# A change to a kernel

A Trainium2 kernel in raw Bass. Each change is traced through the code before it is run; then its result is given, and at the end why.

## The inputs

From the reference program:

~~~python
D_MODEL = 1024
BATCH = 1
SEQ = 512
DEPTH = 1
HEAD_DIM = 64
FOX_HEADS = 6
FOX_WIDTH = FOX_HEADS * HEAD_DIM
POOL_GROUPS = 4
POOL_GROUP_DIM = 64
POOL_WINDOWS = (2, 4, 8, 16)
POOL_WIDTH = POOL_GROUPS * POOL_GROUP_DIM
NSA_HEADS = 6
NSA_KV_HEADS = 2
NSA_REP = NSA_HEADS // NSA_KV_HEADS
NSA_WIDTH = NSA_HEADS * HEAD_DIM
KV_WIDTH = NSA_KV_HEADS * HEAD_DIM
N_BRANCH = 3
CMP_LEN = 32
CMP_STRIDE = 16
CMP_HIDDEN = 256
SEL_BLOCK = 64
SEL_TOPN = 16
WINDOW = 512
FORCE_SCORE = 1.0e4
Q_BLOCK = 128
MIX_WIDTH = FOX_WIDTH + POOL_WIDTH + NSA_WIDTH
IN_SPLITS = (FOX_WIDTH, FOX_WIDTH, FOX_WIDTH, FOX_HEADS, POOL_WIDTH, NSA_WIDTH,
             KV_WIDTH, KV_WIDTH, KV_WIDTH, KV_WIDTH, KV_WIDTH, KV_WIDTH, NSA_HEADS * N_BRANCH)
IN_WIDTH = 3 * FOX_WIDTH + FOX_HEADS + POOL_WIDTH + NSA_WIDTH + 6 * KV_WIDTH + NSA_HEADS * N_BRANCH
MEM_LEN = 256
MEM_HEADS = 4
MEM_HEAD_DIM = D_MODEL // MEM_HEADS
N_GROUPS = 4
EXPERTS_PER_GROUP = 4
FINE_TOP_K = 2
EXPERT_FF = 512
~~~

The reference program's inputs, by name, type and shape:

~~~text
x: float32 [1, 512, 1024]
mem: float32 [1, 256, 1024]
mix_norm_g: float32 [1, 1024]
w_in: float32 [1, 1024, 2584]
fox_forget_b: float32 [1, 6]
pool_w: float32 [1, 4, 64, 64]
pool_scale: float32 [1, 256]
cmp_pe_k: float32 [1, 32, 64]
cmp_pe_v: float32 [1, 32, 64]
cmp_w1_k: float32 [1, 2048, 256]
cmp_w2_k: float32 [1, 256, 64]
cmp_w1_v: float32 [1, 2048, 256]
cmp_w2_v: float32 [1, 256, 64]
nsa_gate_b: float32 [1, 18]
w_out: float32 [1, 1024, 1024]
xattn_norm_g: float32 [1, 1024]
mem_norm_g: float32 [1, 1024]
xattn_wq: float32 [1, 1024, 1024]
xattn_wk: float32 [1, 1024, 1024]
xattn_wv: float32 [1, 1024, 1024]
xattn_wo: float32 [1, 1024, 1024]
ffn_norm_g: float32 [1, 1024]
router_coarse_w: float32 [1, 1024, 4]
router_coarse_b: float32 [1, 4]
router_fine_w: float32 [1, 1024, 16]
router_fine_b: float32 [1, 16]
exp_w_gate: float32 [1, 16, 1024, 512]
exp_w_up: float32 [1, 16, 1024, 512]
exp_w_down: float32 [1, 16, 512, 1024]
final_norm_g: float32 [1024]
~~~

## The kernel

This version passes the check below. Parts that the changes do not touch are left out, as marked.

~~~python
import concourse.bass as bass
from concourse import mybir
from contextlib import ExitStack
F32 = mybir.dt.float32
F32R = mybir.dt.float32r
BF16 = mybir.dt.bfloat16
I32 = mybir.dt.int32
ALU = mybir.AluOpType
ACT = mybir.ActivationFunctionType
AX = mybir.AxisListType
P = 128
D = 1024
KD = D // P
T = 512
NT = T // P
DH = 64
FOX_H = 6
NSA_H = 6
NSA_G = 2
NSA_R = NSA_H // NSA_G
FOX_W = FOX_H * DH
POOL_W = 256
# ... lines 23 to 25 left out
SMALL_W = FOX_H + 3 * NSA_H
CMP_LEN, CMP_STRIDE = 32, 16
N_CMP = T // CMP_STRIDE - 1
CMP_PAD = 32
CMP_HID = 256
MEM = 256
MT = MEM // P
MEM_H = 4
NEXP = 16
NGRP = 4
# ... lines 36 to 39 left out
ROUT_W = NGRP + NEXP
PIECE = 2048
RAW = 3
CPART = 1024
SPLIT = 2
MRAW, MSPLIT = 6, 3
# ... lines 46 to 52 stand in the diff
    names = ["fq", "fk", "fv", "ff", "pool", "nq", "kcm", "vcm", "ksl", "vsl", "kwn", "vwn", "gate"]
    widths = [FOX_W, FOX_W, FOX_W, FOX_H, POOL_W, NSA_W] + [KV_W] * 6 + [3 * NSA_H]
# ... lines 55 to 59 left out
def build(nc, A, C, out):
    O = offsets()
    with ExitStack() as ctx:
        def sb(name, shape, dt=F32):
            return ctx.enter_context(nc.sbuf_tensor(name, shape, dt))
        def sem(name):
            return ctx.enter_context(nc.semaphore(name))
        def dram(name, shape, dt=F32):
# ... lines 68 to 71 left out
        with nc.sbuf_tensor("ahi", [P, KD, T], F32R) as ahi, nc.sbuf_tensor("alo", [P, KD, T], F32R) as alo:
# ... lines 73 to 79 left out
        with nc.sbuf_tensor("cw_hi", [P, CPART], F32R) as cw_hi, nc.sbuf_tensor("cw_lo", [P, CPART], F32R) as cw_lo:
            pass
        gbc = sb("gbc", [P, D])
        tok = sb("tok", [P, 4, D])
# ... lines 84 to 93 stand in the diff
        gT = sb("gT", [P, 2, 2, 2 * N_CMP])
        pcon = sb("pcon", [P, 2, 17])
        pscale_t = sb("pscale_t", [P, 2])
        bias24 = sb("bias24", [P, SMALL_W])
        rbias = sb("rbias", [P, ROUT_W])
        half = sb("half", [P, 1])
        stat = sb("stat", [P, 3, 20])
# ... lines 101 to 115 left out
        ps = [ctx.enter_context(nc.psum_tensor(f"ps{i}", [P, 512], F32)) for i in range(8)]
# ... lines 117 to 143 left out
        X, at = carve(0, NT, D)
# ... lines 145 to 150 left out
        H3, at = carve(NT * D + KD * (T + MEM), NT, D)
# ... lines 152 to 155 left out
        KG = [tok[:, 2 + b, :].rearrange("p (g t) -> p g t", g=NSA_G) for b in range(2)]
        Pr = [work[:, 512 * b:512 * b + 512] for b in range(3)] + [tok[:, 0, 0:512]]
        PTr = [work[:, 1536 + 512 * b:2048 + 512 * b] for b in range(2)] + [tok[:, 0, 512:1024]]
        tri = work[:, 0:T]
        vwT = tok[:, 3, 0:T]
        cw_raw = tok[:, 1, :]
# ... lines 162 to 169 stand in the diff
        Ub, Sa, Sb = (work[:, UW * b:UW * (b + 1)] for b in range(3))
        pooled = work[:, 3 * UW:3 * UW + 2 * T].rearrange("p (f t) -> p f t", f=2)
        identb, maskb, maskc, sut, ones = (bfc[:, P * b:P * (b + 1)] for b in range(5))
        invw, corr, pscale = pcon[:, :, 0:1], pcon[:, :, 1:17], pscale_t[:, :].unsqueeze(2)
# ... lines 174 to 190 left out
        win, wout = A["w_in"][0], A["w_out"][0]
# ... lines 192 to 194 left out
        KEY = {}
# ... lines 196 to 200 left out
        def two(key, w, c0, eng="act"):
# ... lines 202 to 219 left out
        def quarter(key, w, b, tiles, eng):
            src = w[512 * (b % 2):512 * (b % 2 + 1), 512 * (b // 2):512 * (b // 2 + 1)]
# ... lines 222 to 233 left out
        ND = len(pieces)
        NMP = ND + 4
        ORDER = sorted(KEY, key=KEY.get)
        of_piece = [[g for g, x in enumerate(groups) if x[0] == n] for n in range(ND)]
# ... lines 238 to 260 left out
        def moe_full(m):
            i = m % RING
            if i < RAW:
                return raw_full[(ND + i) % RAW], raw_need[ND - RAW + i] + 16 * (m // RING + 1)
            return rawx_full[i - RAW], 16 * (m // RING + 1)
        def moe_split(m):
            i = m % MSPLIT
# ... lines 268 to 274 stand in the diff
        UN = []
        for i in range(NT):
            UN += [(i, "c", g, 0) for g in range(NSA_G)] + [(i, "f", h, i + 1) for h in range(FOX_H)]
            UN += [(i, b, h, i + 1) for h in range(NSA_H) for b in "sw"]
        UX = [(i, "x", h, MT) for i in range(NT) for h in range(MEM_H)]
# ... lines 280 to 313 left out
        PA = Phase("A", UN, 0)
        PX = Phase("X", UX, 72)
# ... lines 316 to 320 left out
        evac = {"act": sem("evac_act"), "dve": sem("evac_dve")}
        ident_in = sem("ident_in")
        const_in = sem("const_in")
        const2_in = sem("const2_in")
        small_in = sem("small_in")
# ... lines 326 to 333 left out
        h_done = sem("h_done")
        ntp_done = sem("ntp_done")
        ntp_hi = sem("ntp_hi")
        ntp_lo = sem("ntp_lo")
        half_set = sem("half_set")
        bf_done = sem("bf_done")
        sm_hi = sem("sm_hi")
        sm_lo = sem("sm_lo")
        smallT_mm = sem("smallT_mm")
        zT_done = sem("zT_done")
        rows_zero = sem("rows_zero")
        small_mm = sem("small_mm")
# ... lines 346 to 381 left out
        x_in = [sem(f"x_in{t}") for t in range(NT)]
        dch = sem("dve_chain")
# ... lines 384 to 389 stand in the diff
        onehot_done = sem("onehot_done")
# ... lines 391 to 415 left out
        NX, NM, N2, N3, N4 = 0, NT, NT + MT, 2 * NT + MT, 3 * NT + MT
        block = ctx.enter_context(nc.Block())
        def wait_consumed(eng, n):
            eng.wait_ge(grp_done, of_piece[n][-1] + 1)
        @block.sync
        def _(sp):
            def load_piece(n):
                if n >= RAW:
                    sp.wait_ge(lo_done, n - RAW + 1)
                for c0, src in pieces[n]:
                    w = src.shape[2]
                    dst = raw[:, n % RAW, :].rearrange("p (k n) -> p k n", k=src.shape[1])[:, :, c0:c0 + w]
                    sp.dma_start(dst, src).then_inc(raw_full[n % RAW], 16)
            x_t = A["x"][0].rearrange("(t p) d -> t p d", p=P)
            m_t = A["mem"][0].rearrange("(t p) d -> t p d", p=P)
            sp.dma_start(X[:, 0, :], x_t[0]).then_inc(x_first[0], 16)
            sp.dma_start(gbc[:, :], A["mix_norm_g"].to_broadcast([P, D])).then_inc(gain_full, 16)
            load_piece(0)
            for t in range(1, NT):
                sp.dma_start(X[:, t, :], x_t[t]).then_inc(x_first[t], 16)
            load_piece(1)
# ... lines 437 to 445 stand in the diff
                else:
                    sp.wait_ge(ntp_done, 2 * NT)
# ... lines 448 to 453 stand in the diff
                    sp.wait_ge(cum_done, 2)
# ... lines 455 to 460 left out
            sp.wait_ge(PA.scores_done, PA.sidx[last_fox] + 1)
            for t in range(NT):
                sp.dma_start(X[:, t, :], x_t[t]).then_inc(x_in[t], 16)
            load_piece(KEY["out2"])
            sp.wait_ge(PA.pv_done, len(UN))
# ... lines 466 to 470 left out
            def load_expert(w, e, half_, m):
                src = w[bass.ds(e, 1), :, :].rearrange("e (p k) f -> p (e k f)", p=P)
                src = src[:, PIECE * half_:PIECE * (half_ + 1)]
                sp.dma_start(moe_raw(m), src).then_inc(moe_full(m)[0], 16)
            for m, (w, e) in enumerate(((wg, 0), (wg, 0), (wu, 0), (wu, 0), (wg, 1), (wg, 1))):
                if m < RAW:
                    sp.wait_ge(lo_done, ND + m - RAW + 1)
                else:
                    sp.wait_ge(grp_done, of_piece[KEY["xo0"]][0] + 1)
                load_expert(w, e, m % 2, m)
            for t in range(NT):
                sp.wait_ge(evac["dve"], evacs(of_piece[ND - 1][t], "dve"))
                sp.dma_start(xod[t * P:(t + 1) * P, :], X[:, t, :]).then_inc(xo_out, 16)
                sp.wait_ge(h_done, N3 + t + 1)
# ... lines 485 to 493 stand in the diff
                sp.wait_ge(h3_out[t], 16)
# ... lines 495 to 499 left out
            def load_turn(j, m0, loads):
                for i, (w, e) in enumerate(loads):
                    sp.wait_ge(lo_done, 6 * (j - 2) + (ND + i + 1))
# ... lines 503 to 525 left out
        def _(pool):
# ... lines 527 to 530 left out
            def rms(q):
# ... lines 532 to 535 left out
                pool.tensor_tensor(stat[:, 2, q:q + 1], stat[:, 1, q:q + 1], half[:, :], ALU.pow).then_inc(rms_done, 1)
            for q in range(NT):
                rms(q)
            pool.dma_start(tri, C["tri"]).then_inc(const_in, 16)
            pool.dma_start(bias24[:, 0:FOX_H], A["fox_forget_b"].to_broadcast([P, FOX_H])).then_inc(const_in, 16)
# ... lines 541 to 546 stand in the diff
            for kv, c in enumerate("kv"):
                pool.dma_start(w2[:, kv, :, :], A[f"cmp_w2_{c}"][0].rearrange("(k p) n -> p k n", p=P))\
                    .then_inc(const2_in, 16)
            pool.wait_ge(pad_done, 1)
            for g in range(4):
                lo = DH * (g % 2)
                pool.dma_start(wpool[lo:lo + DH, g // 2, lo:lo + DH], A["pool_w"][0, g]).then_inc(const2_in, 16)
            pool.dma_start(tabs[:, :], C["tabs"]).then_inc(const2_in, 16)
            pool.dma_start(rbias[:, 0:NGRP], A["router_coarse_b"].to_broadcast([P, NGRP])).then_inc(const2_in, 16)
            pool.dma_start(rbias[:, NGRP:], A["router_fine_b"].to_broadcast([P, NEXP])).then_inc(const2_in, 16)
            pool.wait_ge(h_done, NT)
# ... lines 558 to 582 left out
            def add():
# ... lines 584 to 622 left out
        def _(act):
            a = nc.scalar
            chain = [0]
            def link(ins):
                chain[0] += 1
                ins.then_inc(ach, 1)
                act.wait_ge(ach, chain[0])
            act.dma_start(ident[:, :], C["ident"]).then_inc(ident_in, 16)
            g_x, g_m, g_f, g_o = (A[n] for n in ("xattn_norm_g", "mem_norm_g", "ffn_norm_g", "final_norm_g"))
            def split(n):
# ... lines 633 to 635 left out
                a.activation(whi[:, n % SPLIT, :], raw[:, n % RAW, :], ACT.Copy).then_inc(hi_done, 1)
            def split_expert(m, h=None):
                full, need = moe_full(m)
                act.wait_ge(full, need if h is None else 16 * h + need)
# ... lines 640 to 652 stand in the diff
                for b in range(2):
                    act.wait_ge(ntp_done, 2 * q + b + 1)
                    src = ps[4 + 2 * (q % 2) + b][:, :].rearrange("p (k t) -> p k t", k=4)
                    a.activation(dst[:, 4 * b:4 * b + 4, t * P:(t + 1) * P], src, ACT.Copy).then_inc(ntp_hi, 1)
            def part_hi(i):
                if i == 0:
                    act.wait_ge(h_done, NX + NT)
                act.wait_ge(cw_in, 16 * (i + 1))
                act.wait_ge(cw_used, i)
                a.activation(cw_hi[:, :], cw_raw, ACT.Copy).then_inc(cw_hi_done, 1)
# ... lines 663 to 670 left out
            def evacuate(n):
                key = ORDER[n]
                for g in of_piece[n]:
                    _, kind, idx, c0, w, eng = groups[g]
                    if eng != "act":
                        continue
                    act.wait_ge(grp_done, g + 1)
                    b = ps[bank_of[g]]
                    if key == "fq0":
                        ins = heads_out(Qf, 2 * idx, b, DH ** -0.5)
                    elif key == "fk0":
                        ins = heads_out(Kf, 2 * idx, b, 1.0)
                    elif key in ("fq1", "fk1"):
                        kv = key == "fk1"
                        if idx == 0:
                            ins = heads_out(Kf if kv else Qf, 4, b, 1.0 if kv else DH ** -0.5)
                        else:
                            ins = compress_in(int(kv), b)
                    elif key == "nq0":
                        ins = heads_out(Qn, 2 * idx, b, DH ** -0.5)
                    elif key == "nq1":
                        ins = heads_out(Qn, 4, b, DH ** -0.5) if idx == 0 else heads_out(Ks, 0, b, 1.0)
                    elif key == "fv0":
                        ins = a.activation(Vf[:, idx, 0:256], b[:, 0:256], ACT.Copy)
                    elif key == "fv1":
                        a.activation(Vf[:, idx, 256:384], b[:, 0:P], ACT.Copy)
                        ins = a.activation(Vs[:, idx, :], b[:, P:2 * P], ACT.Copy)
                    elif key == "win":
                        ins = heads_out(Kw, 0, b, 1.0) if idx else a.activation(vwT, b[:, :], ACT.Copy)
                    elif key[:2] == "mk":
                        ins = a.activation(KTm[:, 2 * int(key[2]) + idx, :], b[:, 0:MEM], ACT.Copy)
                    elif key[:2] == "mv":
                        c = 512 * (int(key[2]) // 2)
                        ins = a.activation(Vm[:, idx, c:c + 512], b[:, :], ACT.Copy)
                    else:
                        assert key[:2] == "xq"
                        ins = a.activation(QTx[:, 2 * int(key[2]) + idx, :], b[:, :], ACT.Copy,
                                           scale=(D // MEM_H) ** -0.5)
                    ins.then_inc(evac["act"], 1)
                    i = part_after.get((key, idx), NPART) + 1
                    if i < NPART:
                        part_hi(i)
            def split_after(n):
                if n + SPLIT < ND:
                    split(n + SPLIT)
                else:
                    split_expert(n + SPLIT - ND)
# ... lines 718 to 729 left out
            norm_hi(NX + 1, ahi, 1)
            square_x(3)
            norm_hi(NX + 2, ahi, 2)
# ... lines 733 to 741 stand in the diff
            part_hi(0)
# ... lines 743 to 748 stand in the diff
            act.wait_ge(zexp_done, 1)
            a.activation(zz[:, 3, :, 0:FOX_H], zz[:, 2, :, 0:FOX_H], ACT.Ln, bias=1.0).then_inc(zexp_done, 1)
            dense(4)
            act.wait_ge(cum_mm, 1)
            a.activation(cumr[:, 0, :], ps[5][0:FOX_H, :], ACT.Copy).then_inc(cum_done, 1)
            a.activation(cumr[:, 1, :], ps[5][0:FOX_H, :], ACT.Copy, scale=-1.0).then_inc(cum_done, 1)
            for n in range(4, KEY["out0"]):
# ... lines 756 to 758 left out
                if key in ("fk0", "nq1"):
# ... lines 760 to 762 left out
                    a.activation(gsum[:, kv, :], ps[6 + kv][64:64 + NB, 0:CMP_HID], ACT.Copy).then_inc(gpart_done, 1)
# ... lines 764 to 786 left out
            def attention(ph):
                for k in range(ph.steps):
# ... lines 789 to 798 left out
                    if ph.has(u):
                        i, kind, h, nb = ph.units[u]
                        act.wait_ge(ph.tp_done, u + 1)
                        if u >= len(PTr):
                            act.wait_ge(ph.pv_done, u - len(PTr) + 1)
                        rows_, w = (NSA_R * CMP_PAD, P) if kind == "c" else (P, P * nb)
                        a.activation(PTr[u % len(PTr)][0:rows_, 0:w], ps[3 + u % 2][0:rows_, 0:w], ACT.Copy)\
                            .then_inc(ph.pt_done, 1)
                    for r, i, fb in ph.rounds(k):
                        act.wait_ge(ph.ot_done, r + 1)
# ... lines 809 to 817 stand in the diff
            for t in range(MT):
                q = NM + t
                act.wait_ge(mem_in[t], 16)
                act.wait_ge(PA.ot_done, 2 * NT)
# ... lines 822 to 825 left out
            act.wait_ge(h_done, NM + MT)
            act.dma_start(gbc[:, :], g_x.to_broadcast([P, D])).then_inc(gain_full, 16)
            dense(KEY["out2"])
            dense(KEY["out3"])
            for t in range(NT):
                act.wait_ge(evac["dve"], evacs(of_piece[KEY["out3"]][t], "dve"))
# ... lines 832 to 836 left out
            act.wait_ge(h_done, N3)
            act.dma_start(gbc[:, :], g_f.to_broadcast([P, D])).then_inc(gain_full, 16)
            for n in range(KEY["mv0"], KEY["xo0"]):
                dense(n)
            attention(PX)
            for n in range(KEY["xo0"], ND):
                dense(n)
# ... lines 844 to 857 stand in the diff
            a.activation(R[:, 96:112], R[:, 80:96], ACT.Exp).then_inc(r_exp, 1)
            act.wait_ge(r_step, 2)
            a.activation(R[:, 392:396], R[:, 388:392], ACT.Exp).then_inc(r_exp, 1)
            def xg_hi_out(n):
                for b in range(2):
                    act.wait_ge(xg_tp, n + b + 1)
                    a.activation(xghi[:, 4 * b:4 * b + 4, :], ps[2 + b][:, 0:4 * CHUNK].rearrange("p (k t) -> p k t", k=4),
                                 ACT.Copy).then_inc(xg_hi, 1)
# ... lines 866 to 869 left out
            def he_hi_out(n):
                act.wait_ge(he_tp, n)
                a.activation(hehi, ps[6][:, 0:KF * CHUNK].rearrange("p (k t) -> p k t", k=KF), ACT.Copy).then_inc(he_hi, 1)
# ... lines 873 to 876 left out
            split_expert(2)
            xg_hi_out(0)
            split_expert(3)
# ... lines 880 to 888 stand in the diff
                at, j = MRAW * r, 2 * h + (1 + r)
                base = RING * h + (at + 4)
                split_expert(at + 7, h)
                split_expert(at + 8, h)
# ... lines 893 to 919 left out
        def _(dve):
# ... lines 921 to 926 left out
            def link(ins):
                dve.wait_ge(dch, mark(ins))
            link(v.memset(wpool[:, :, :], 0.0))
            for kv in range(2):
# ... lines 931 to 936 stand in the diff
                                ALU.subtract).then_inc(lo_done, 1)
            def split_expert(m, h=None):
                n = ND + m + 1
                dve.wait_ge(hi_done, n if h is None else RING * h + n)
                hi, lo = moe_split(m)
                v.tensor_tensor(lo, moe_raw(m), hi.bitcast(F32), ALU.subtract).then_inc(lo_done, 1)
# ... lines 943 to 950 stand in the diff
                if N3 <= q < N4:
                    dst, src, gain = dst.rearrange("t (k q) -> t q k", k=KD), by_lane(src), by_lane(gain)
                v.scalar_tensor_tensor(dst, src, stat[:, 2, q:q + 1], gain, ALU.mult, ALU.mult).then_inc(h_done, 1)
            def norm_lo(q, dst, hi, t):
                for b in range(2):
                    dve.wait_ge(ntp_hi, 2 * q + b + 1)
                    src = ps[4 + 2 * (q % 2) + b][:, :].rearrange("p (k t) -> p k t", k=4)
                    sl = (slice(None), slice(4 * b, 4 * b + 4), slice(t * P, (t + 1) * P))
                    v.tensor_tensor(dst[sl], src, hi[sl].bitcast(F32), ALU.subtract).then_inc(ntp_lo, 1)
            def part_lo(i):
                dve.wait_ge(cw_hi_done, i + 1)
                v.tensor_tensor(cw_lo[:, :], cw_raw, cw_hi[:, :].bitcast(F32), ALU.subtract).then_inc(cw_lo_done, 1)
            def pool_tile(f, bank):
                v.tensor_copy(Ub[:, 16:UW], bank[:, :]).then_inc(evac["dve"], 1)
                dve.wait_ge(evac["dve"], f + 1)
                lo_w = POOL_WINDOWS[2 * f]
                src, dst = Ub, Sa
                width = 1
                spans = {}
                while width < POOL_WINDOWS[2 * f + 1]:
# ... lines 971 to 975 left out
                    src, dst = dst, (Sb if dst is Sa else Sa)
# ... lines 977 to 987 left out
            def compress_blocks(kv):
# ... lines 989 to 993 left out
                for g in range(NSA_G):
                    src = KG[kv][:, g, :]
# ... lines 996 to 1006 left out
            def evacuate(n, only=range(NT)):
                key = ORDER[n]
                for g in of_piece[n]:
                    _, kind, idx, c0, w, eng = groups[g]
                    if idx not in only:
                        continue
                    if eng != "dve":
                        continue
                    dve.wait_ge(grp_done, g + 1)
                    b = ps[bank_of[g]]
                    if key == "pool":
                        pool_tile(idx, b)
                    else:
                        c = 512 * (int(key[-1]) // 2)
                        if key == "out1":
                            dve.wait_ge(x_in[idx], 16)
                        v.tensor_tensor(X[:, idx, c:c + 512], b[:, :], X[:, idx, c:c + 512], ALU.add)\
                            .then_inc(evac["dve"], 1)
            def split_after(n):
                if n + SPLIT < ND:
                    split(n + SPLIT)
                else:
                    split_expert(n + SPLIT - ND)
# ... lines 1030 to 1035 left out
            for t in range(NT):
                norm(NX + t, X[:, t, :], tok[:, t, :])
                norm_lo(NX + t, alo, ahi, t)
                if t == 0:
# ... lines 1040 to 1058 stand in the diff
                bb = bias24[:, :].unsqueeze(1).to_broadcast([P, NT, SMALL_W])
                link(v.tensor_tensor(zz[:, 0, :, :], z4, bb, ALU.add))
                link(v.tensor_scalar(zz[:, 1, :, :], zz[:, 0, :, :], -1.0, None, ALU.mult))
# ... lines 1062 to 1069 left out
            dve.wait_ge(const2_in, 16 * N_CONST2)
# ... lines 1071 to 1122 left out
            def attention(ph):
                marks = {}
                for k in range(ph.steps):
# ... lines 1126 to 1139 left out
                    if ph.has(u):
# ... lines 1141 to 1147 left out
                        if kind == "c":
                            w = NSA_R * DH
                            c0 = FOX_W + POOL_W + h * w
# ... lines 1151 to 1156 left out
                        else:
                            c0 = FOX_W + POOL_W + h * DH
                            dve.wait_ge(dch, marks[("g", u)])
                            dve.wait_ge(ph.o_done, u)
                            v.scalar_tensor_tensor(ot[:, c0:c0 + DH], b[:, 0:DH], coef[:, c:c + 1], ot[:, c0:c0 + DH],
                                                   ALU.mult, ALU.add).then_inc(ph.o_done, 1)
                    u = k - 1
                    if ph.score(u) and ph.units[u][1] in "sw":
# ... lines 1165 to 1168 left out
                        marks[("g", u)] = mark(v.tensor_tensor(coef[:, c:c + 1], rden[:, c:c + 1], gate, ALU.mult))
                    for r, i, fb in ph.rounds(k):
                        dve.wait_ge(ph.ot_hi, r + 1)
# ... lines 1172 to 1180 stand in the diff
                norm(NM + t, tok[:, t, :])
            dense(KEY["out1"])
            for t in range(MT):
                norm_lo(NM + t, memlo, memhi, t)
# ... lines 1185 to 1195 left out
            attention(PX)
            v.memset(tok[:, 0, :], 0.0).then_inc(zero_done, 1)
# ... lines 1198 to 1222 stand in the diff
            bc4 = [P, NT, 4]
            v.tensor_tensor(sh, Lc, cm.to_broadcast(bc4), ALU.subtract).then_inc(r_step, 1)
            def first_max(src, at, top):
# ... lines 1226 to 1251 left out
            v.tensor_tensor(ohb, R[:, 400:464], R[:, 464:528], ALU.add).then_inc(onehot_done, 1)
# ... lines 1253 to 1264 left out
            link(v.tensor_copy(rank, ps[1][:, 0:NT * NEXP].rearrange("p (t e) -> p t e", t=NT)))
            link(v.tensor_copy(cnt, ps[2][:, 0:NEXP]))
# ... lines 1267 to 1272 stand in the diff
            link(v.tensor_copy(R[:, 620:636], nov[0]))
            cur = 0
# ... lines 1275 to 1308 left out
            for b in range(2):
                m = slice(NT * b, NT * (b + 1))
                v.tensor_tensor(B[:, m, 0, :], B[:, m, 2, :], tokid.unsqueeze(2).to_broadcast([P, NT, NLIST]),
                                ALU.mult).then_inc(hot_done, 1)
            v.tensor_tensor(B[:, :, 1, :], B[:, :, 2, :], R[:, 548:556].unsqueeze(2).to_broadcast(bl), ALU.mult)\
                .then_inc(hot_done, 1)
            v.tensor_tensor(at_slot, siota.unsqueeze(1).to_broadcast([P, NC, CHUNK]),
                            R[:, 1092:1100].unsqueeze(2).to_broadcast([P, NC, CHUNK]), ALU.is_equal).then_inc(hot_done, 1)
            def xg_lo_out(n):
                for b in range(2):
                    dve.wait_ge(xg_hi, n + b + 1)
# ... lines 1320 to 1325 stand in the diff
            v.scalar_tensor_tensor(ltok[0:CHUNK, :], none, dummy[0:CHUNK, :], found[:, 0:NLIST], ALU.mult, ALU.add).then_inc(list_done, 1)
            v.tensor_copy(lwt[0:CHUNK, :], found[:, NLIST:2 * NLIST]).then_inc(list_done, 1)
            split_expert(2)
# ... lines 1329 to 1344 left out
            def gated(n_silu, n_used, n_tp=None):
                dve.wait_ge(silu_done, n_silu)
                dve.wait_ge(used, n_used)
                if n_tp is not None:
                    dve.wait_ge(he_tp, n_tp)
                lanes = "s (q k) -> s q k"
                v.tensor_tensor(he.rearrange("s (k q) -> s q k", k=KF), sg.rearrange(lanes, k=KF),
                                ps[1][0:CHUNK, :].rearrange(lanes, k=KF), ALU.mult).then_inc(he_done, 1)
            def he_lo_out(n):
                dve.wait_ge(he_hi, n)
                v.tensor_tensor(helo, ps[6][:, 0:KF * CHUNK].rearrange("p (k t) -> p k t", k=KF), hehi.bitcast(F32),
# ... lines 1356 to 1366 stand in the diff
                at, j = MRAW * r, 2 * h + (1 + r)
                for m in (7, 8, 9, 10):
                    split_expert(at + m, h)
                gated(j + 1, RING * h + (at + 8), j)
# ... lines 1371 to 1386 left out
        def _(pe):
            mm = nc.tensor.matmul
            def three(out_, ahi_, alo_, bhi_, blo_, first, last):
                mm(out_, ahi_, bhi_, start=first, stop=False)
                mm(out_, ahi_, blo_, start=False, stop=False)
                return mm(out_, alo_, bhi_, start=False, stop=last)
            def part(i):
                kv, q = i // 4, i % 4
                bank = ps[6 + kv]
# ... lines 1396 to 1408 left out
            def dense(n):
# ... lines 1410 to 1414 left out
                for g in of_piece[n]:
                    _, kind, idx, c0, w, eng = groups[g]
                    if before_bank[g] is not None:
                        e = groups[before_bank[g]][5]
                        pe.wait_ge(evac[e], evacs(before_bank[g], e))
                    bank = ps[bank_of[g]]
                    if ORDER[n] in ("out0", "xo0"):
                        pe.wait_ge((PA if ORDER[n] == "out0" else PX).ot_lo, 2 * (idx + 1))
                    if kind == "H":
                        tc = slice(idx * P, (idx + 1) * P)
                        h4, l4 = (x[:, n % SPLIT, :].rearrange("p (k n) -> p k n", k=KF) for x in (whi, wlo))
                        for k in range(KF):
                            kk = KF * c0 + k
# ... lines 1428 to 1433 stand in the diff
                            wc = slice(c0, c0 + P)
                            ins = three(bank[:, 0:nt], hi[:, k, wc], lo[:, k, wc], xh[:, k, :], xl[:, k, :],
                                        k == 0, k == KD - 1)
                        else:
                            tc = slice(idx * P, (idx + 1) * P)
                            if n == 0 and k == 0:
                                pe.wait_ge(ntp_lo, 2 * (idx + 1))
# ... lines 1441 to 1447 left out
                    if (ORDER[n], idx) == ("pool", 0):
                        pe.wait_ge(gelu_done, 2)
                        for m in range(4):
                            w = 2 * N_CMP
                            ins = nc.tensor.transpose(ps[6][:, w * m:w * (m + 1)],
                                                      gtok[:, m // 2, P * (m % 2):P * (m % 2 + 1)], ident[0:w, 0:w])
# ... lines 1454 to 1460 stand in the diff
                    for m in range(4):
                        c = (4 * b + m) * P
                        ins = nc.tensor.transpose(ps[4 + 2 * (q % 2) + b][:, m * P:(m + 1) * P],
                                                  src[:, c:c + P], ident[:, :])
                    ins.then_inc(ntp_done, 1)
            pe.wait_ge(ident_in, 16)
# ... lines 1467 to 1486 stand in the diff
            pe.wait_ge(const_in, 16 * N_CONST)
            for t in range(NT):
                ins = mm(ps[5][0:FOX_H, t * P:T], zz[:, 4, t, 0:FOX_H], tri[:, 0:T - t * P],
                         start=(t == 0), stop=(t == NT - 1))
            ins.then_inc(cum_mm, 1)
            for n in range(5, KEY["out0"]):
                dense(n)
                if ORDER[n] == "pool":
                    pe.wait_ge(gT_done, 1)
                    pe.wait_ge(const2_in, 16 * N_CONST2)
# ... lines 1497 to 1505 left out
                if ORDER[n] == "fv1":
# ... lines 1507 to 1509 left out
                    for b in range(2):
# ... lines 1511 to 1514 left out
                        for r in range(NSA_R):
                            for i in range(NT):
                                c0 = w * i + CMP_PAD * r
# ... lines 1518 to 1529 left out
            def attention(ph):
                for k in range(ph.steps):
                    if ph.score(k):
                        i, kind, h, nb = ph.units[k]
                        s = ph.sidx[k]
                        bank = ps[s % 3]
# ... lines 1536 to 1549 left out
                    if ph.has(u):
                        i, kind, h, nb = ph.units[u]
                        bank = ps[3 + u % 2]
# ... lines 1553 to 1566 left out
                    if ph.has(u):
                        i, kind, h, nb = ph.units[u]
                        bank = ps[5 + u % 2]
# ... lines 1570 to 1599 left out
            pe.wait_ge(evac["dve"], evacs(of_piece[KEY["out0"]][0] - 1, "dve"))
# ... lines 1601 to 1609 left out
            pe.wait_ge(ntp_lo, 2 * (NM + MT))
# ... lines 1611 to 1613 left out
            for n in range(KEY["mv0"], KEY["xo0"]):
                if ORDER[n] == "xq0":
                    pe.wait_ge(ntp_lo, 2 * N3)
                dense(n)
            pe.wait_ge(evac["act"], evacs(of_piece[KEY["xo0"]][0] - 1, "act"))
# ... lines 1619 to 1632 stand in the diff
                for s in range(t + 1):
                    ins = mm(ps[1][:, NEXP * t:NEXP * (t + 1)], ones if s < t else sut, ohb[:, s, :],
                             start=(s == 0), stop=(s == t))
            ins.then_inc(rank_mm, 1)
# ... lines 1637 to 1642 stand in the diff
                    c = (4 * b + m) * P
                    for t in range(NT):
                        ins = mm(ps[2 + b][:, m * CHUNK:(m + 1) * CHUNK], H3[:, t, c:c + P], first_hot[:, t, :],
# ... lines 1646 to 1718 left out
_INS = ["x", "mem", "mix_norm_g", "w_in", "fox_forget_b", "pool_w", "cmp_w1_k", "cmp_w2_k", "cmp_w1_v",
# ... lines 1720 to 1748 left out
def kernel(**inputs):
# ... lines 1750 to 1757 left out
        return nc.dram_tensor(name, a.shape, mybir.dt.from_np(a.dtype), kind="ExternalInput").ap()
    A = {n: give(f"in_{n}", _np.asarray(inputs[n])) for n in _INS}
# ... lines 1760 to 1768 left out
~~~

## The check

Each version is built for the chip and then run in the instruction-level simulator with its race detector on. The run must end, and the outputs must be finite and agree with the reference within bounds. A version can fail by a data race, a semaphore race, a deadlock, NaN or inf, wrong values, a read of memory that it has not written, or a refusal by the build. The simulator fills memory that was never written with NaN and refuses most reads of bytes that still belong to an earlier tile.

## Change 1, to the kernel above

~~~diff
--- before.py
+++ after.py
@@ -46,7 +46,7 @@
 RING = 2 * MRAW
 DRING = 4
 CHUNK = 96
-N_CONST, N_CONST2 = 5, 12
+N_CONST, N_CONST2 = 6, 12
 MAXCH = NEXP + (2 * T) // CHUNK + 1
 NLIST = MAXCH + 1
 def offsets():
@@ -84,10 +84,11 @@
         work = sb("work", [P, 2624])
         ident = sb("ident", [P, P])
         bfc = sb("bfc", [P, 5 * P], BF16)
-        wsm_hi = sb("wsm_hi", [P, KD, SMALL_W], F32R)
-        wsm_lo = sb("wsm_lo", [P, KD, SMALL_W], F32R)
-        wrt_hi = sb("wrt_hi", [P, KD, ROUT_W], F32R)
-        wrt_lo = sb("wrt_lo", [P, KD, ROUT_W], F32R)
+        wsm2 = sb("wsm2", [P, KD, 2 * SMALL_W], F32R)
+        wrt2 = sb("wrt2", [P, KD, 2 * ROUT_W], F32R)
+        gf = sb("gf", [P, KD])
+        fold_s = sb("fold_s", [2 * SMALL_W, SMALL_W])
+        fold_r = sb("fold_r", [2 * ROUT_W, ROUT_W])
         w2 = sb("w2", [P, 2, 2, DH])
         pe2 = sb("pe2", [P, 2, 16])
         wpool = sb("wpool", [P, 2, P])
@@ -162,8 +163,8 @@
         gtok = work[0:2 * N_CMP, 0:2 * CMP_HID].rearrange("p (k n) -> p k n", k=2)
         wsm = work[:, 1800:1800 + KD * SMALL_W].rearrange("p (k c) -> p k c", k=KD)
         wrt = work[:, 2000:2000 + KD * ROUT_W].rearrange("p (k c) -> p k c", k=KD)
-        zT = work[0:SMALL_W, 1280:1280 + T]
-        rT = work[0:ROUT_W, 2080:2080 + T]
+        zT = work[0:2 * SMALL_W, 1280:1280 + T]
+        rT = work[0:2 * ROUT_W, 2080:2080 + T]
         UW = T + 16
         bf_stage = work[:, 640:640 + 5 * P]
         cumr = work[0:FOX_H, 1600:1600 + 2 * T].rearrange("p (b t) -> p b t", b=2)
@@ -268,7 +269,6 @@
             if i < SPLIT:
                 return whi[:, (ND + i) % SPLIT, :], wlo[:, (ND + i) % SPLIT, :]
             return s2_hi[:, :], s2_lo[:, :]
-        LATE_K = 58
         LATE_SPLITS = (KEY["win"], ND - 2, ND - 1)
         def evacs(g, eng):
             return sum(x[5] == eng for x in groups[:g + 1])
@@ -384,6 +384,9 @@
         ach = sem("act_chain")
         route_mm = sem("route_mm")
         rT_done = sem("rT_done")
+        scaled_done = sem("router_scaled")
+        fold_done = sem("fold_done")
+        router_in = sem("router_in")
         logits_done = sem("logits_done")
         r_step = sem("r_step")
         r_exp = sem("r_exp")
@@ -437,9 +440,6 @@
             load_piece(2)
             sp.dma_start(wsm[:, :, 0:FOX_H], cols(win, O["ff"], FOX_H)).then_inc(small_in, 16)
             sp.dma_start(wsm[:, :, FOX_H:SMALL_W], cols(win, O["gate"], 3 * NSA_H)).then_inc(small_in, 16)
-            for w, c0 in ((A["router_coarse_w"][0], 0), (A["router_fine_w"][0], NGRP)):
-                src = w.rearrange("(p k) n -> p k n", p=P)
-                sp.dma_start(wrt[:, :, c0:c0 + src.shape[2]], src).then_inc(small_in, 16)
             def load_part(i):
                 if i:
                     sp.wait_ge(cw_lo_done, i)
@@ -448,6 +448,10 @@
                 sp.dma_start(cw_raw.rearrange("p (j n) -> p j n", j=4), cmp_w[i // 4][i % 4]).then_inc(cw_in, 16)
             for n in range(3, KEY["out0"]):
                 load_piece(n)
+                if n == 3:
+                    for w, c0 in ((A["router_coarse_w"][0], 0), (A["router_fine_w"][0], NGRP)):
+                        src = w.rearrange("(k p) n -> p k n", p=P)
+                        sp.dma_start(wrt[:, :, c0:c0 + src.shape[2]], src).then_inc(router_in, 16)
                 for i in {4: (0,), 6: (1,), 7: (2, 3), 8: (4, 5), 9: (6, 7)}.get(n, ()):
                     load_part(i)
                 if n == 9:
@@ -485,9 +489,10 @@
                 sp.dma_start(h3d[t * P:(t + 1) * P, :], H3[:, t, :]).then_inc(h3_out[t], 16)
             sp.wait_ge(xo_out, 16 * NT)
             sp.wait_ge(h_done, N4)
+            sp.wait_ge(ntp_done, 2 * N4)
             for m in (6, 7):
                 load_expert(wu, 1, m % 2, m)
-            sp.wait_ge(route_mm, 1)
+            sp.wait_ge(route_mm, 2)
             for m in (8, 9):
                 load_expert(wd, 0, m % 2, m)
             for t in range(NT):
@@ -541,6 +546,8 @@
             pool.dma_start(bias24[:, FOX_H:], A["nsa_gate_b"].to_broadcast([P, 3 * NSA_H])).then_inc(const_in, 16)
             for kv, c in enumerate("kv"):
                 pool.dma_start(pe2[:, kv, :], A[f"pe_{c}"]).then_inc(const_in, 16)
+            pool.dma_start(gf[:, :], A["ffn_norm_g"].rearrange("a (k p) -> p (a k)", p=P),
+                           allow_slow_non_contiguous=True).then_inc(const_in, 16)
             pool.dma_start(bf_stage, C["bf"]).then_inc(const2_in, 16)
             pool.dma_start(pcon[:, :, :], C["pool"]).then_inc(const2_in, 16)
             pool.dma_start(pscale_t[:, :], A["pscale"]).then_inc(const2_in, 16)
@@ -640,13 +647,13 @@
                 if m < SPLIT:
                     wait_consumed(act, ND + m - SPLIT)
                 elif m < MSPLIT:
-                    act.wait_ge(route_mm, 1)
+                    act.wait_ge(route_mm, 2)
                 else:
                     free = m - MSPLIT + 1
                     act.wait_ge(used, free if h is None else RING * h + free)
                 a.activation(moe_split(m)[0], moe_raw(m), ACT.Copy).then_inc(hi_done, 1)
             def square(q, src, dst=None):
-                if NT <= q < N4:
+                if NT <= q < N3:
                     act.wait_ge(ntp_done, 2 * (q - 1))
                 a.activation(tok[:, 2 + q % 2, :] if dst is None else dst, src, ACT.Square, accum_out=stat[:, 0, q:q + 1]).then_inc(ss_done, 1)
             def norm_hi(q, dst, t):
@@ -733,9 +740,8 @@
             split(1)
             norm_hi(NX + 3, ahi, 3)
             dense(0)
-            act.wait_ge(small_in, 16 * 4)
-            a.activation(wsm_hi[:, :, :], wsm[:, :, :], ACT.Copy).then_inc(sm_hi, 1)
-            a.activation(wrt_hi[:, :, :], wrt[:, :, :], ACT.Copy).then_inc(sm_hi, 1)
+            act.wait_ge(small_in, 16 * 2)
+            a.activation(wsm2[:, :, 0:SMALL_W], wsm[:, :, :], ACT.Copy).then_inc(sm_hi, 1)
             dense(1)
             act.wait_ge(f_done, 1)
             a.activation(blk[0][:, :, 0:NB], Fb.rearrange("p a b c -> p a (b c)"), ACT.Copy).then_inc(fhi_done, 1)
@@ -743,6 +749,8 @@
             dense(2)
             act.wait_ge(f_done, 2)
             a.activation(blk[1][:, :, 0:NB], Fb.rearrange("p a b c -> p a (b c)"), ACT.Copy).then_inc(fhi_done, 1)
+            act.wait_ge(scaled_done, 1)
+            a.activation(wrt2[:, :, 0:ROUT_W], wrt[:, :, :], ACT.Copy).then_inc(sm_hi, 1)
             dense(3)
             act.wait_ge(z_done, 1)
             a.activation(zz[:, 2, :, :], zz[:, 1, :, :], ACT.Exp).then_inc(zexp_done, 1)
@@ -809,9 +817,8 @@
                         src = ph.ot_bank(r)[:, 0:P * len(fb)].rearrange("p (k t) -> p k t", k=len(fb))
                         a.activation(ahi[:, fb[0]:fb[0] + len(fb), i * P:(i + 1) * P], src, ACT.Copy)\
                             .then_inc(ph.ot_hi, 1)
-                    if ph is PA and k == LATE_K:
-                        split_after(KEY["win"])
             attention(PA)
+            split_after(KEY["win"])
             act.wait_ge(h_done, NM)
             act.dma_start(gbc[:, :], g_m.to_broadcast([P, D])).then_inc(gain_full, 16)
             dense(KEY["out0"])
@@ -844,14 +851,23 @@
             act.wait_ge(zero_done, 1)
             act.dma_start(h3d[T:T + P, :], tok[:, 0, :]).then_inc(zero_out, 16)
             act.dma_start(xod[T:T + P, :], tok[:, 0, :]).then_inc(zero_out, 16)
+            def square_last(t):
+                act.wait_ge(evac["dve"], evacs(of_piece[ND - 1][t], "dve"))
+                square(N3 + t, X[:, t, :], H3[:, t, :])
+            def router_out(b):
+                act.wait_ge(route_mm, b + 1)
+                a.activation(rT[:, 2 * P * b:2 * P * (b + 1)], ps[b][0:2 * ROUT_W, 0:2 * P], ACT.Copy).then_inc(rT_done, 1)
+            act.wait_ge(PX.pv_done, len(UX))
+            for t in range(3):
+                square_last(t)
             for t in range(NT):
-                act.wait_ge(evac["dve"], evacs(of_piece[ND - 1][t], "dve"))
-                square(N3 + t, X[:, t, :])
-                if t:
-                    norm_hi(N3 + t - 1, ahi, t - 1)
-            norm_hi(N3 + NT - 1, ahi, NT - 1)
+                norm_hi(N3 + t, ahi, t)
+            router_out(0)
+            square_last(3)
+            router_out(1)
             split_after(ND - 2)
             split_after(ND - 1)
+            act.wait_ge(h_done, N4)
             act.dma_start(gbc[:, :], g_o.rearrange("(a n) -> a n", a=1).to_broadcast([P, D])).then_inc(gain_full, 16)
             R = work[:, 0:2048]
             act.wait_ge(r_step, 1)
@@ -880,9 +896,9 @@
             split_expert(4)
             silu(2, 1)
             split_expert(5)
-            split_expert(6)
             xg_hi_out(2)
             he_hi_out(1)
+            split_expert(6)
             act.wait_ge(route_done, 1)
             pairs = act.value_load(etab[0:1, MAXCH:MAXCH + 1], min_val=NEXP // 2 - 1, max_val=(MAXCH - 3) // 2)
             def turn(h, r, last):
@@ -931,6 +947,9 @@
                 v.memset(blk[kv][:, :, NB:64].bitcast(F32), 0.0).then_inc(pad_zero, 1)
             link(v.memset(Vc[0:NSA_R * CMP_PAD, :, :], 0.0))
             v.memset(Kc[:, :, :], 0.0).then_inc(pad_done, 1)
+            dve.wait_ge(ident_in, 16)
+            for s, n in ((fold_s, SMALL_W), (fold_r, ROUT_W)):
+                v.tensor_tensor(s[:, :], ident[0:2 * n, 0:n], ident[0:2 * n, n:2 * n], ALU.add).then_inc(fold_done, 1)
             def split(n):
                 dve.wait_ge(hi_done, n + 1)
                 v.tensor_tensor(wlo[:, n % SPLIT, :], raw[:, n % RAW, :], whi[:, n % SPLIT, :].bitcast(F32),
@@ -943,8 +962,6 @@
             def by_lane(ap):
                 return ap.rearrange("t (q k) -> t q k", k=KD)
             def norm(q, src, dst=None):
-                if q == N3:
-                    dve.wait_ge(PX.pv_done, len(UX))
                 dve.wait_ge(rms_done, q + 1)
                 dst = tok[:, 2 + q % 2, :] if dst is None else dst
                 gain = gbc[:, :]
@@ -1040,19 +1057,23 @@
                     split(0)
             split(1)
             dense(0)
-            dve.wait_ge(sm_hi, 2)
-            v.tensor_tensor(wsm_lo[:, :, :], wsm[:, :, :], wsm_hi[:, :, :].bitcast(F32), ALU.subtract).then_inc(sm_lo, 1)
-            v.tensor_tensor(wrt_lo[:, :, :], wrt[:, :, :], wrt_hi[:, :, :].bitcast(F32), ALU.subtract).then_inc(sm_lo, 1)
+            dve.wait_ge(sm_hi, 1)
+            v.tensor_tensor(wsm2[:, :, SMALL_W:], wsm[:, :, :], wsm2[:, :, 0:SMALL_W].bitcast(F32), ALU.subtract)\
+                .then_inc(sm_lo, 1)
             dense(1)
             dve.wait_ge(smallT_mm, 1)
-            v.tensor_copy(zT, ps[5][0:SMALL_W, :]).then_inc(zT_done, 1)
+            v.tensor_copy(zT, ps[5][0:2 * SMALL_W, :]).then_inc(zT_done, 1)
             dve.wait_ge(const_in, 16 * N_CONST)
             compress_blocks(0)
             compress_lo(0)
             part_lo(0)
             compress_blocks(1)
             dense(2)
+            dve.wait_ge(router_in, 32)
+            v.tensor_tensor(wrt, wrt, gf[:, :].unsqueeze(2).to_broadcast([P, KD, ROUT_W]), ALU.mult).then_inc(scaled_done, 1)
             compress_lo(1)
+            dve.wait_ge(sm_hi, 2)
+            v.tensor_tensor(wrt2[:, :, ROUT_W:], wrt, wrt2[:, :, 0:ROUT_W].bitcast(F32), ALU.subtract).then_inc(sm_lo, 1)
             def gate_logits():
                 dve.wait_ge(small_mm, 1)
                 z4 = ps[4][:, 0:NT * SMALL_W].rearrange("p (t c) -> p t c", t=NT)
@@ -1172,9 +1193,8 @@
                         src = ph.ot_bank(r)[:, 0:P * len(fb)].rearrange("p (k t) -> p k t", k=len(fb))
                         sl = (slice(None), slice(fb[0], fb[0] + len(fb)), slice(i * P, (i + 1) * P))
                         v.tensor_tensor(alo[sl], src, ahi[sl].bitcast(F32), ALU.subtract).then_inc(ph.ot_lo, 1)
-                    if ph is PA and k == LATE_K:
-                        split_after(KEY["win"])
             attention(PA)
+            split_after(KEY["win"])
             dense(KEY["out0"])
             dve.wait_ge(gain_full, 32)
             for t in range(MT):
@@ -1198,25 +1218,26 @@
             for n in range(KEY["xo0"], ND - 1):
                 dense(n)
             dve.wait_ge(gain_full, 64)
+            def norm_last(t):
+                norm(N3 + t, X[:, t, :], H3[:, t, :])
             evacuate(ND - 1, (0, 1))
-            for t in range(NT):
-                norm(N3 + t, X[:, t, :], H3[:, t, :])
-                if t + 2 < NT:
-                    evacuate(ND - 1, (t + 2,))
-                if t:
-                    norm_lo(N3 + t - 1, alo, ahi, t - 1)
-            norm_lo(N3 + NT - 1, alo, ahi, NT - 1)
+            norm_last(0)
+            evacuate(ND - 1, (2,))
+            norm_last(1)
+            norm_lo(N3, alo, ahi, 0)
+            evacuate(ND - 1, (3,))
+            for t in range(1, NT):
+                norm_lo(N3 + t, alo, ahi, t)
+            norm_last(2)
+            norm_last(3)
             R = work[:, 0:2048]
             def r3(at, c, t=NT):
                 return R[:, at:at + t * c].rearrange("p (t c) -> p t c", t=t)
-            split_after(ND - 2)
-            split_after(ND - 1)
             L = r3(0, ROUT_W)
-            dve.wait_ge(route_mm, 1)
-            v.tensor_copy(rT, ps[3][0:ROUT_W, :]).then_inc(rT_done, 1)
             dve.wait_ge(logits_done, 1)
-            link(v.tensor_tensor(L, ps[0][:, 0:NT * ROUT_W].rearrange("p (t c) -> p t c", t=NT),
-                                 rbias[:, :].unsqueeze(1).to_broadcast([P, NT, ROUT_W]), ALU.add))
+            link(v.tensor_tensor(L, ps[2][:, 0:NT * ROUT_W].rearrange("p (t c) -> p t c", t=NT),
+                                 stat[:, 2, N3:N4].unsqueeze(2).to_broadcast([P, NT, ROUT_W]), ALU.mult))
+            link(v.tensor_tensor(L, L, rbias[:, :].unsqueeze(1).to_broadcast([P, NT, ROUT_W]), ALU.add))
             Lc, Lf = L[:, :, 0:NGRP], L[:, :, NGRP:]
             sh, ex, cm = r3(80, 4), r3(96, 4), r3(112, 1)
             link(v.tensor_reduce(R[:, 112:116], Lc, AX.X, ALU.max))
@@ -1267,6 +1288,7 @@
             for t in range(NT):
                 v.tensor_scalar(first_hot[:, t, :], siota, rank[:, t, 0:1], R[:, 636 + t:637 + t],
                                 ALU.is_equal, ALU.mult).then_inc(first_done, 1)
+            split_after(ND - 2)
             link(v.tensor_scalar(nov[0], cnt, float(CHUNK), None, ALU.is_gt))
             for c in range(2, -(-T // CHUNK)):
                 link(v.scalar_tensor_tensor(nov[0], cnt, float(CHUNK * c), nov[0], ALU.is_gt, ALU.add))
@@ -1320,6 +1342,7 @@
                     v.tensor_tensor(xglo[:, 4 * b:4 * b + 4, :], ps[2 + b][:, 0:4 * CHUNK].rearrange("p (k t) -> p k t", k=4),
                                     xghi[:, 4 * b:4 * b + 4, :].bitcast(F32), ALU.subtract).then_inc(xg_lo, 1)
             xg_lo_out(0)
+            split_after(ND - 1)
             dve.wait_ge(list_mm, 1)
             none, found = tok[0:CHUNK, 1, 0:NLIST], ps[7][0:CHUNK, :]
             link(v.tensor_scalar(none, found[:, 2 * NLIST:3 * NLIST], -1.0, 1.0, ALU.mult, ALU.add))
@@ -1356,11 +1379,11 @@
                                 ALU.subtract).then_inc(he_lo, 1)
             split_expert(3)
             split_expert(4)
+            gated(1, 4)
+            xg_lo_out(2)
             split_expert(5)
-            gated(1, 4)
+            he_lo_out(1)
             split_expert(6)
-            xg_lo_out(2)
-            he_lo_out(1)
             dve.wait_ge(route_done, 1)
             pairs = dve.value_load(etab[0:1, MAXCH:MAXCH + 1], min_val=NEXP // 2 - 1, max_val=(MAXCH - 3) // 2)
             def turn(h, r, last):
@@ -1428,6 +1451,8 @@
                             ins = three(bank[:, :], xh[:, kk, tc], xl[:, kk, tc], h4[:, k, :], l4[:, k, :],
                                         kk == 0, kk == KD - 1)
                         ins.then_inc(grp_done, 1)
+                        if (ORDER[n], idx) == ("xo3", 2):
+                            norm_transposes(N3, X[:, 0, :])
                         continue
                     for k in range(KD):
                         if kind == "F":
@@ -1454,7 +1479,10 @@
                         ins.then_inc(gT_mm, 1)
             def norm_transposes(q, src=None):
                 src = tok[:, 2 + q % 2, :] if src is None else src
-                pe.wait_ge(h_done, q + 1)
+                if q < N3:
+                    pe.wait_ge(h_done, q + 1)
+                else:
+                    pe.wait_ge(evac["dve"], evacs(of_piece[ND - 1][q - N3], "dve"))
                 if q >= 2:
                     pe.wait_ge(ntp_lo, 2 * (q - 1))
                 for b in range(2):
@@ -1467,20 +1495,25 @@
             norm_transposes(NX, tok[:, 0, :])
             dense(0)
             dense(1)
-            def narrow(bank, w_hi, w_lo, n):
+            def narrow(bank, w2, n, t0, w):
                 for k in range(KD):
-                    ins = three(bank[0:n, 0:T], w_hi[:, k, :], w_lo[:, k, :], ahi[:, k, :], alo[:, k, :],
-                                k == 0, k == KD - 1)
+                    x_hi, x_lo = ahi[:, k, t0:t0 + w], alo[:, k, t0:t0 + w]
+                    if k == KD - 1:
+                        mm(bank[0:n, 0:w], w2[:, k, 0:n], x_lo, start=False, stop=False)
+                    ins = mm(bank[0:2 * n, 0:w], w2[:, k, :], x_hi, start=(k == 0), stop=(k == KD - 1))
+                    if k < KD - 1:
+                        mm(bank[0:n, 0:w], w2[:, k, 0:n], x_lo, start=False, stop=False)
                 return ins
-            def to_tokens(bank, src, n):
+            def to_tokens(bank, src, fold, n):
                 for t in range(NT):
-                    ins = nc.tensor.transpose(bank[:, t * n:(t + 1) * n], src[:, t * P:(t + 1) * P], ident[0:n, 0:n])
+                    ins = mm(bank[:, t * n:(t + 1) * n], src[:, t * P:(t + 1) * P], fold[:, :], start=True, stop=True)
                 return ins
             pe.wait_ge(sm_lo, 1)
-            narrow(ps[5], wsm_hi, wsm_lo, SMALL_W).then_inc(smallT_mm, 1)
+            narrow(ps[5], wsm2, SMALL_W, 0, T).then_inc(smallT_mm, 1)
             dense(2)
             pe.wait_ge(zT_done, 1)
-            to_tokens(ps[4], zT, SMALL_W).then_inc(small_mm, 1)
+            pe.wait_ge(fold_done, 2)
+            to_tokens(ps[4], zT, fold_s, SMALL_W).then_inc(small_mm, 1)
             dense(3)
             dense(4)
             pe.wait_ge(lf_done, 1)
@@ -1619,14 +1652,15 @@
             attention(PX)
             for n in range(KEY["xo0"], ND):
                 dense(n)
-            for t in range(NT):
-                norm_transposes(N3 + t, H3[:, t, :])
-            pe.wait_ge(ntp_lo, 2 * N4)
+            for t in range(1, NT):
+                norm_transposes(N3 + t, X[:, t, :])
             pe.wait_ge(sm_lo, 2)
             pe.wait_ge(evac["dve"], evacs(len(groups) - 1, "dve"))
-            narrow(ps[3], wrt_hi, wrt_lo, ROUT_W).then_inc(route_mm, 1)
-            pe.wait_ge(rT_done, 1)
-            to_tokens(ps[0], rT, ROUT_W).then_inc(logits_done, 1)
+            for b in range(2):
+                pe.wait_ge(ntp_lo, 2 * (N3 + 2 * b + 2))
+                narrow(ps[b], wrt2, ROUT_W, 2 * P * b, 2 * P).then_inc(route_mm, 1)
+            pe.wait_ge(rT_done, 2)
+            to_tokens(ps[2], rT, fold_r, ROUT_W).then_inc(logits_done, 1)
             pe.wait_ge(onehot_done, 1)
             ohb = work[:, 2048:2080].bitcast(BF16).rearrange("p (t e) -> p t e", t=NT)
             for t in range(NT):
@@ -1637,6 +1671,7 @@
             for s in range(NT):
                 ins = mm(ps[2][:, 0:NEXP], ones, ohb[:, s, :], start=(s == 0), stop=(s == NT - 1))
             ins.then_inc(rank_mm, 1)
+            pe.wait_ge(h_done, N4)
             pe.wait_ge(first_done, NT)
             for b in range(2):
                 for m in range(4):
~~~

### Trace

1. The diff, hunk by hunk.
   - `N_CONST` goes from 5 to 6.
   - `wsm_hi/lo` and `wrt_hi/lo` become `wsm2` (48 columns per k) and `wrt2` (40). `gf`, `fold_s` [48,24] and `fold_r` [40,20] are new.
   - `zT` grows to 48 partitions and `rT` to 40.
   - `LATE_K` goes; `split_after(KEY["win"])` follows attention.
   - `scaled_done`, `fold_done` and `router_in` are new.
   - The router weights load later, as `(k p)`.
   - SP waits on `ntp_done` and on `route_mm` 2.
   - Pool loads `gf`.
   - ACT squares the last norm into `H3` and copies `rT`.
   - DVE scales `wrt`, applies the row statistic to the logits, and splits experts later.
   - PE transposes X instead of H3, and uses banks 0, 1 and 2.

2. Space. Removed: 2·8·24·4 + 2·8·20·4 = 2816 bytes. Added: 1536 + 1280 + 32 + 96 + 80 = 3024. Growth is 208 bytes per partition, which is small; the total cannot be formed.

3. Constants. `const_in` receives tri, two bias loads, two `pe2` loads and `gf`: 6·16 = 96, equal to `16 * N_CONST`. DVE waits for it before `compress_blocks(0)`, so `gf` is present before the scale. The source view `a (k p) -> p (a k)` with a=1 gives gf[p,k] = g[128k+p], and `wrt` loaded as `(k p) n` has the same feature at (p,k). The 4-byte runs carry an explicit permission argument.

4. Is the fold algebra right? `narrow` puts w_hi·x_hi in rows 0..n-1, w_lo·x_hi in rows n..2n-1, and adds w_hi·x_lo to rows 0..n-1. Fold row j and row j+n each carry a 1 in column j, so `mm(src, fold)` sums both halves. The three products of `three` are all present.

5. Accumulation bits. At k=0 the first matmul writes `bank[0:2n]` with start. The Trainium skill's PSUM page says this clears whole 32-partition quadrants of the bank, and a later write without start adds where the bit is set. For n=24, 48 rows cover two quadrants; the x_lo matmul on rows 0:24 follows it and adds. At k=7 the x_lo matmul comes first and the 2n-row one carries stop. In `to_tokens` each start clears bits only; earlier columns keep their data and nobody accumulates on them.

6. Who writes `fold_s` and `fold_r`? DVE does, after `ident_in` 16; PE waits `fold_done` 2. Both inputs start at partition 0. ACT issues the ident DMA first, so no cycle forms.

7. The longer life of `wrt` (work 2000:2160).
   - SP loads it at n=3, and `router_in` reaches 32. DVE scales it in place; `scaled_done` releases ACT's hi copy; `sm_hi` 2 releases DVE's subtraction, which also orders DVE's own read after write.
   - Can `cumr` (partitions 0:6, columns 1600:2624) overwrite it early? ACT writes `cumr` after `cum_mm`, which needs `zz` values that DVE makes from `gate_logits` onward, after the subtraction. VectorE is strict FIFO, so the read precedes.
   - `bf_stage`, `zT` and `wsm` end at 1280, 1792 and 1992. Where `Fb` lies is left out.

8. Could `scaled_done` make a cycle? ACT waits for it after its own `dense(2)` and second `blk` copy; DVE reaches the scale after `dense(2)`, needing ACT's splits from that same earlier `dense(2)`. SP reaches n=3 on `lo_done` 1. DVE's later `sm_hi` 2 wait meets ACT before `dense(3)`. All resolve.

9. The late split of `win`. ACT and DVE both move it to just after `attention(PA)`, ahead of `dense(out0)`, so the order of `hi_done` and `lo_done` is kept. PE needs that piece only after attention.

10. Last norm with N3=10, N4=14.
    - PE transposes X[:,0] after group xo3 idx 2, waiting for DVE's evacuation of idx 0. DVE reaches it after `gain_full` 64, which does not depend on this PE step.
    - N3 is even, so banks 4 and 5. Are those free? `evacuate` of xo3 idx 0 follows `attention(PX)` on DVE, and the dense bank table is left out; the old code wrote those banks while idx 2 and 3 could still be waiting for evacuation.
    - `norm_hi(N3)` overwrites `ahi` token columns 0:128. Its `ntp_done` comes after xo3 idx 0 on PE, and matmuls complete in order, so the old reads are over.

11. Progress by hand. ACT: squares 0..2, `norm_hi` 0..3, `router_out(0)`, square 3, `router_out(1)`. DVE: evacuate 0,1; norm 0; evacuate 2; norm 1; lo 0; evacuate 3; lo 1..3; norms 2, 3. PE's N3+2 needs `ntp_lo` 2·11=22, met by lo 0; N3+3 needs 24, met by lo 1. `narrow` b=0 needs 24, b=1 needs 28. Nothing there needs square 3, which waits only for `narrow` 0 and evacuation 3. No cycle.

12. Removed waits. DVE's `PX.pv_done` wait is gone. ACT now takes it before squaring into H3, and DVE's H3 write needs `rms_done` from that square. DVE's R write follows `logits_done`, itself after `rT_done` 2. ACT's `rT` (2080:2592) overlays `PTr[1]`, but ACT has waited for all PV work.

13. X is now read by transposes after SP might reuse it. SP waits `xo_out`, `h_done` N4 and the new `ntp_done` 28 before loads 6 and 7. `gbc` is reloaded only after ACT's new `h_done` N4 wait. PE reads H3 for the gather after its own `h_done` N4.

14. Banks. `narrow` writes ps[0] and ps[1] after every evacuation; ACT reads bank 0 while PE writes bank 1. Logits go to ps[2], read by DVE before `onehot_done`, after which PE writes ps[1] and ps[2] again. `rT_done` 2 covers ACT's bank reads. The logits equal (x·gw)·r + b, with `stat` complete at `rms_done` 14.

15. Expert splits. DVE keeps 0,1,2,3,4,5,6 and ACT the same order, so the cumulative counts still name the same splits. `split_after(ND-1)` precedes the `list_mm` wait. Could moving split 6 behind `he_hi_out(1)` hang? It would if PE made the first he transposes only after using piece 6. Pieces 4 and 5 are the second expert's gate and 6 and 7 its up weights, written to ps[1] that `gated` reads; `gated(1,4)` needs only `used` 4, and split 5 precedes `he_lo_out(1)`. PE's order there is left out, and no printed line shows a cycle.

16. Forecast. The riskiest access is the early PE read of X and rewrite of `ahi`, closed by the `evac["dve"]` wait and in-order matmuls, with SP's `ntp_done` wait guarding X's reuse. A residual risk lies in the unseen PE expert order and `Fb`. A pass is the likeliest result.

Verdict before the run: it passes the check (chance of passing: 79 in 100).

### Result

The version passed the check. It also gave the right result on a Trainium2 chip.

## Why change 1 passed

A near version failed with a semaphore race:

~~~text
SemaphoreRace: Activation (I-863) waits for semaphore $140 small_in >= 32, which can be met by SP (I-62) (incremented it to 16), SP (I-63) (incremented it to 32) and also by SP (I-66) (incremented it to 48), SP (I-67) (incremented it to 64): on hardware the wait may pass after either.
~~~

From that version to this one:

~~~diff
--- before.py
+++ after.py
@@ -387,4 +387,5 @@
         scaled_done = sem("router_scaled")
         fold_done = sem("fold_done")
+        router_in = sem("router_in")
         logits_done = sem("logits_done")
         r_step = sem("r_step")
@@ -451,5 +452,5 @@
                     for w, c0 in ((A["router_coarse_w"][0], 0), (A["router_fine_w"][0], NGRP)):
                         src = w.rearrange("(k p) n -> p k n", p=P)
-                        sp.dma_start(wrt[:, :, c0:c0 + src.shape[2]], src).then_inc(small_in, 16)
+                        sp.dma_start(wrt[:, :, c0:c0 + src.shape[2]], src).then_inc(router_in, 16)
                 for i in {4: (0,), 6: (1,), 7: (2, 3), 8: (4, 5), 9: (6, 7)}.get(n, ()):
                     load_part(i)
@@ -1069,5 +1070,5 @@
             compress_blocks(1)
             dense(2)
-            dve.wait_ge(small_in, 16 * 4)
+            dve.wait_ge(router_in, 32)
             v.tensor_tensor(wrt, wrt, gf[:, :].unsqueeze(2).to_broadcast([P, KD, ROUT_W]), ALU.mult).then_inc(scaled_done, 1)
             compress_lo(1)
~~~

The change splits four loads that the old code waited for together. Previously ACT's `act.wait_ge(small_in, 16 * 4)` could pass only when all four had landed. Now ACT needs just the two `wsm` loads: `act.wait_ge(small_in, 16 * 2)`.

SP issues the two router loads after `load_piece(3)`, which waits for `lo_done` 1. That waits neither for ACT's wait on `small_in` nor for the two `wsm` loads to land. The line that keeps the new wait sound is `.then_inc(router_in, 16)`: `small_in` totals 32, so 32 means both `wsm` loads, and DVE's `dve.wait_ge(router_in, 32)` means both `wrt` loads.

The near version used `.then_inc(small_in, 16)` for the router loads. Its message names SP (I-62) and (I-63) bringing 32, with (I-66) and (I-67) bringing 48 and 64, likely the two `wsm` and two `wrt` loads. The rule behind the message: an increment that the wait did not count, but by which the wait can also be met, races when it is ordered after neither the wait nor the increments that the wait counted.

The Trainium skill's DMA page gives the chip side: two DMAs in flight on one semaphore can fill the count before the earlier has fully landed. ACT could then copy incomplete `wsm`; that harm was not run.

The trace in hindsight. The outcome was right, but no step tested the deciding point. Step 7's "`router_in` reaches 32" gives the count without asking why `small_in` no longer serves; ACT's lowered wait was never examined.

Step 9 is false: "late split of `win`". `split_after(KEY["win"])` runs `split(n + SPLIT)`, the piece two after `win`; `win` is itself used before attention.

Step 11 overreaches in "Nothing there needs square 3": DVE's norm 3, which the step lists, waits for `rms_done` 14 and so for square 3. Its "waits only for `narrow` 0 and evacuation 3" holds in effect: on ACT square 3 also follows all four `norm_hi` calls, hence `ntp_done` 28, but PE issues those transposes before `narrow` 0. No cycle results.

Step 15's "`gated(1,4)` needs only `used` 4" is false: `gated` also waits for `silu_done` 1.

Steps 7, 10 and 15 left doubts on omitted lines: `Fb`, the bank table and PE's expert order. The pass settles them for the checker, and the chip result was right.

To carry over. When a change moves some DMA loads later and lowers a wait on the semaphore they shared, check that any later load that still increments that semaphore is ordered after the wait or after the increments that the wait counts. The count must identify one definite set of loads, and the loads being read must be in that set or be known complete in some other way.
